# A change to a kernel

A Trainium2 kernel in raw Bass. Each change is traced through the code before it is run; then its result is given, and at the end why.

## The inputs

From the reference program:

~~~python
D_MODEL = 1024
BATCH = 1
SEQ = 256
DEPTH = 2
DEC_BATCH = 8
DEC_SEQ = 4
PAST_LEN = 2048
PAGE_SIZE = 128
N_MIXERS = 2
N_A_LAYERS = (DEPTH + 1) // 2
N_B_LAYERS = DEPTH // 2
D_RNN = D_MODEL
N_RG_BLOCKS = 16
RG_BLOCK = D_RNN // N_RG_BLOCKS
RG_CONV_W = 4
RG_C = 8.0
D_CONV = D_MODEL
CONF_CONV_W = 31
N_KEYS = 128
N_EXPERTS = N_KEYS * N_KEYS
N_RHEADS = 8
D_KEY = 256
D_HALF = D_KEY // 2
TOPK = 16
EXPERT_BLOCK = 128
EPS = 1e-6
kernel_name = 'hawk_conformer_peer_hybrid_step'
~~~

The reference program's inputs, by name, type and shape:

~~~text
x_prompt: float32 [1, 256, 1024]
x_sample: float32 [8, 4, 1024]
state_rglru_h: float32 [1, 8, 1024]
state_rglru_conv: float32 [1, 8, 3, 1024]
state_conformer_conv: float32 [1, 8, 30, 1024]
norm_mix: float32 [2, 1024]
norm_ffn: float32 [2, 1024]
norm_final: float32 [1024]
rg_w_in: float32 [1, 1024, 2048]
rg_conv_w: float32 [1, 4, 1024]
rg_conv_b: float32 [1, 1024]
rg_w_a: float32 [1, 16, 64, 64]
rg_b_a: float32 [1, 1024]
rg_w_i: float32 [1, 16, 64, 64]
rg_b_i: float32 [1, 1024]
rg_lambda: float32 [1, 1024]
rg_w_out: float32 [1, 1024, 1024]
cf_w_pw1: float32 [1, 1024, 2048]
cf_b_pw1: float32 [1, 2048]
cf_dw_w: float32 [1, 31, 1024]
cf_dw_b: float32 [1, 1024]
cf_ln_g: float32 [1, 1024]
cf_ln_b: float32 [1, 1024]
cf_w_pw2: float32 [1, 1024, 1024]
cf_b_pw2: float32 [1, 1024]
peer_w_q: float32 [2, 1024, 2048]
peer_sub_keys: float32 [2, 8, 2, 128, 128]
peer_u: float32 [2, 16384, 1024]
peer_v: float32 [2, 16384, 1024]
~~~

## The kernel

This version passes the check below. Parts that the changes do not touch are left out, as marked.

~~~python
from contextlib import ExitStack
import concourse.bass as bass
from concourse import mybir
ALU = mybir.AluOpType
ACT = mybir.ActivationFunctionType
AX_X = mybir.AxisListType.X
F32 = mybir.dt.float32
F32R = mybir.dt.float32r
BF16 = mybir.dt.bfloat16
U32 = mybir.dt.uint32
P = 128
D = 1024
CH = D // P
TP = 256
NSEQ, SL = 8, 4
TS = NSEQ * SL
T = TP + TS
RG_W, CF_W = 4, 31
SIDE_TAPS = 14
HEADS, KEYS, TOPK = 8, 128, 16
GROUPS = 2 * HEADS
PICKS = HEADS * TOPK
EPS = 1e-6
RG_C = 8.0
LOWEST = -3.0e38
DEPTH = 2
SLOTS = 4
LANDS = 2
LEAD = 3
HELD = 90
HS = 38
BLOCKS = ((0, HS), (HS, HELD), (HELD, HELD + HS))
IN0, IN_N = 0, 16
OUT0, OUT_N = 16, 8
Q0, Q_N = 24, 16
UA0 = 40
STREAM_V = ((104, 1), (136, 3), (232, 1), (264, 1))
HT = 64
def stream_u(e):
    k = e - HT
    return UA0 + e if k < 0 else 136 + 3 * (k // 2) + 1 + k % 2
def stream_v(e, half):
    start, stride = STREAM_V[2 * (e // HT) + half]
    return start + stride * (e % HT // 2)
def layer_slabs():
    slabs = [("IN", r, r - IN0) for r in range(IN_N)]
    slabs += [("OUT", r, r - OUT0) for r in range(OUT0, OUT0 + OUT_N)]
    slabs += [("Q", r, r - Q0) for r in range(Q0, Q0 + Q_N)]
    slabs += [("U", stream_u(e), e) for e in range(HELD)]
    parts = (("V", 0, 1, 0), ("V", 0, 0, 1), ("U", 2), ("V", 1, 0, 1), ("V", 1, 1, 2),
             ("V", 2, 1, 2), ("V", 2, 0, 3))
    for part in parts:
        lo, hi = BLOCKS[part[1]]
        if part[0] == "U":
# ... lines 55 to 58 left out
LAYER = layer_slabs()
SLABS = len(LAYER)
TOTAL = DEPTH * SLABS
PASSES = 4
PASS_HALF = (1, 0, 1, 0)
PASS_ENDS = [max(r for r, s in enumerate(LAYER) if s[0] == "V" and s[3] == p) for p in range(PASSES)]
PASS_STARTS = [min(r for r, s in enumerate(LAYER) if s[0] == "V" and s[3] == p) for p in range(PASSES)]
V_AT = [r for r, s in enumerate(LAYER) if s[0] == "V"]
V_INDEX = {r: i for i, r in enumerate(V_AT)}
U_INDEX = {r: i for i, r in enumerate(r for r, s in enumerate(LAYER) if s[0] == "U")}
PAIRS = len(V_INDEX)
RAW = 6
POOL_END = 46
BY_POOL = [n % SLABS < POOL_END and not LEAD <= n % SLABS < Q0 + RAW + LEAD for n in range(TOTAL)]
GTOK = (12, 8, 12)
GCH = [T // t for t in GTOK]
GATE0 = [sum(GCH[:b]) for b in range(len(BLOCKS))]
GATES = sum(GCH)
ROUTED = 77
def gate_schedule():
    at = []
    for b in range(len(BLOCKS)):
        kind = [(s[0], s[2] // HELD * 2 + (s[2] % HELD >= HS)) if s[0] in "UV" else None for s in LAYER]
        made = max(r for r, k in enumerate(kind) if k == ("U", b))
        first = ROUTED if b == 0 else made + 1
        last = min(r for r, k in enumerate(kind) if k == ("V", b)) - 4
        if b == 1:
            first = min(r for r, k in enumerate(kind) if k == ("V", 0))
        room = [1.5 if LAYER[r][0] == "V" else 2.3 for r in range(first, last + 1)]
        total, done, r = sum(room), 0.0, first - 1
        for c in range(GCH[b]):
            while done <= total * c / GCH[b] and r < last:
                r += 1
                done += room[r - first]
            at.append(r)
    return at
ONEHOTS_AT = gate_schedule()
LATE = (4, 5, 6, 7, 0, 1, 2, 3)
USE_IN, USE_Q, USE_U, USES = 0, 8, 8 + (Q_N - RAW) // 2, 8 + (Q_N - RAW) // 2 + 64
X_OUT, X_ALL = 8, 8 + 4 * PASSES
SUM_MIX, SUM_FFN, SUM_PIVOT, SUM_MEAN, SUM_VAR, SUM_FINAL = (0, 2), (1, 6), 3, 4, 5, 7
SQ_ACT = {0: 4, 1: 12, 2: 16, 5: 24, 6: 32, 7: 36}
SQ_DVE = {0: 4, 2: 5, 7: 6}
SRC_LRU, SRC_FFN, SRC_FINAL = 0, (CH, 2 * CH), 3 * CH
PIVOT = 4
PUB_MIX, PUB_OUT, PUB_RAW, PUB_FFN = (0, 4), (1, 5), (2, 6), (3, 7)
READS = 2 * (CH - 1)
CF_STORES = 1 + CH
TERMS = 3
SCORED = 9
ADDED = 5
TURN_AT = (74, 75)
EXP_AT = (55, 68, 74)
PICKS_AT = (75, 76)
COLS, _n = {}, 0
for _name, _w in (("norm_mix", 16), ("norm_ffn", 16), ("norm_final", 8), ("rg_conv_w", 32),
                  ("rg_conv_b", 8), ("rg_b_a", 8), ("rg_b_i", 8), ("rg_lambda", 8),
                  ("cf_b_pw1", 16), ("cf_dw_w", CF_W * 8), ("cf_dw_b", 8), ("cf_ln_g", 8),
                  ("cf_ln_b", 8), ("cf_b_pw2", 8), ("state_h", 64), ("state_conv", 192)):
    COLS[_name] = _n
    _n += _w
NCOL = _n
EXT = TP + RG_W - 1 + NSEQ * (SL + RG_W - 1)
EXT_S = TP + RG_W - 1
ZEXT = TP + CF_W - 1 + NSEQ * (SL + CF_W - 1)
ZEXT_S = TP + CF_W - 1
ZROW = SL + CF_W - 1
def build(nc, x0, stream, cols_d, keys_d, blocks_d, cstate_d, y_d, h_d, rgc_d, cfp_d, cfs_d):
    with ExitStack() as ctx:
        def sb(name, shape, dt=F32):
            return ctx.enter_context(nc.sbuf_tensor(name, shape, dt))
        def sem(name):
            return ctx.enter_context(nc.semaphore(name))
# ... lines 132 to 149 left out
        rg_last = sb("rg_last", [P, CH, 1 + NSEQ, RG_W - 1])
        flat = hidden[:, :, :].rearrange("p a t -> p (a t)")
        def view(base, lo, *dims):
            n = 1
            for d in dims:
                n *= d
            v = base[:, lo:lo + n]
            names = "abcd"[:len(dims)]
            if len(dims) > 1:
                v = v.rearrange(f"p ({' '.join(names)}) -> p {' '.join(names)}",
                                **dict(zip(names, dims)))
            return v
        CT = CH * T
        gate = view(flat, 0, CH, T)
        xc = view(flat, CT, CH, T)
        r_h = view(flat, 2 * CT, CH, T)
        i_g = view(flat, 3 * CT, CH, T)
        a_g = view(flat, 4 * CT, CH, T)
        u_g = view(flat, 5 * CT, CH, T)
        ext = view(flat, 6 * CT, CH, EXT)
        z_ext = view(flat, 0, CH, ZEXT)
        wide_w = view(flat, 60 * T, CH, SL, ZROW)
        CV0 = CH * ZEXT
        cv = view(flat, CV0, CH, T)
        sq_cf = view(flat, CV0 + CT, CH, T)
        glu_gate = view(flat, CV0 + 2 * CT, 2, T)
        pivot = view(flat, CV0 + 2 * CT + 2 * T, T)
        mean = view(flat, CV0 + 2 * CT + 3 * T, T)
        var = view(flat, CV0 + 2 * CT + 4 * T, T)
        half_in = view(flat, CV0 + 2 * CT + 5 * T, T)
        Q_SLOT, TOP_SLOT, SCORE_SLOT = 16, 44, 48
        q_t = view(flat, Q_SLOT * T, GROUPS, T)
        TOPS = (2 * GROUPS + 4) * TOPK
        scores = [view(flat, SCORE_SLOT * T + u * GROUPS * KEYS, (GROUPS, GROUPS, 4)[u], KEYS) for u in range(3)]
        top_v = [view(flat, TOP_SLOT * T + u * GROUPS * TOPK, (GROUPS, GROUPS, 4)[u], TOPK) for u in range(3)]
        top_i = [view(flat, TOP_SLOT * T + TOPS + u * GROUPS * TOPK, (GROUPS, GROUPS, 4)[u], TOPK).bitcast(U32)
                 for u in range(3)]
        CAND_SLOT, SQ_SLOT = 64, 82
        picks_tok = view(flat, (CAND_SLOT + 8) * T, 2, 3, PICKS)
        picks_smp = view(flat, (CAND_SLOT + 11) * T, 3, TS)
        picks = view(flat, (CAND_SLOT + 12) * T, 3, T)
        B, C, E = 0, 2048, 4096
        work_f = work[:, :]
        work_b = work[:, :].bitcast(BF16)
        sq = view(flat, SQ_SLOT * T, CH, T)
        keys = view(work_f, B, GROUPS, KEYS)
        blocks = view(work_f, C, 2, CH, P)
        cstate = view(work_f, C, CH, NSEQ, CF_W - 1)
        conv_prod = view(work_f, E, NSEQ, SL, ZROW)
        diag = view(flat, CAND_SLOT * T, SIDE_TAPS, P)
        cv_side = view(work_f, C, 2, 2, TP)
        cand = [view(flat, CAND_SLOT * T, h, TOPK * TOPK) for h in (HEADS, HEADS, 2)]
        best = [view(work_f, E, h, TOPK) for h in (HEADS, HEADS, 2)]
        pos = [view(work_f, E + 128, h, TOPK).bitcast(U32) for h in (HEADS, HEADS, 2)]
        pos_ab = [view(work_f, E + 256, 2, h, TOPK).bitcast(U32) for h in (HEADS, HEADS, 2)]
        pos_f = [view(work_b, 2 * (E + 512), h, 2, TOPK) for h in (HEADS, HEADS, 2)]
        top_f = [view(work_b, 2 * (E + 640), 2 * h, TOPK, 2) for h in (HEADS, HEADS, 2)]
        hot = [view(work_b, 2 * C, 2 * h, TOPK, TOPK) for h in (HEADS, HEADS, 2)]
        iota_rep = view(work_b, 2 * (E + 896), KEYS, 2)
        picks_b = view(work_b, 2 * (E + 1024), 2, T)
        gate_terms = view(work_b, 2 * (E + 1312), TERMS, T)
        iota_a = view(work_b, 2 * (E + 1744), TOPK, TOPK)
        def onehot_views(b, buf):
            base, tok, n = 2 * (C, B)[buf], GTOK[b], BLOCKS[b][1] - BLOCKS[b][0]
            j = view(work_b, base, tok // 2, KEYS, 2)
            mask = view(work_b, base + tok * KEYS, tok // 2, n, 2)
            terms = [view(work_b, base + tok * (KEYS + (k + 1) * n), tok // 2, n, 2) for k in range(TERMS)]
            assert tok * (KEYS + (TERMS + 1) * n) <= 4096
            return j, mask, terms
        ps = ctx.enter_context(nc.psum_tensor("ps", [P, 8, 512], F32))
        LIN, NORM, GBANK, ACC = 0, 2, 2, 4
        SMP_BANK = 7
        def score_bank(u):
            return 2 + u % 5
        def out_bank(n):
            return (LIN, LIN + 1, ACC)[n % 3]
        def pair_bank(n):
            return (LIN, LIN + 1, 6, 7)[n % 4]
        def gate_bank(j):
            return (2, 3, 5, 6, 7)[j % 5]
        landed = [sem(f"landed_{k}") for k in range(LANDS)]
        w_hi_ready = sem("w_hi_ready")
        lo_by_pool = sem("lo_by_pool")
        lo_by_dve = sem("lo_by_dve")
        slab_used = sem("slab_used")
        evacuated = [sem("evacuated_0"), sem("evacuated_1")]
        acc_done = sem("acc_done")
        x_in = [sem("x_in_0"), sem("x_in_1")]
        loaded = sem("loaded")
        loaded_l = sem("loaded_l")
        consts_ready = sem("consts_ready")
        x_updated = sem("x_updated")
        sq_act = sem("sq_act")
        sq_dve = sem("sq_dve")
        summed = sem("summed")
        sq_added = sem("sq_added")
        table_ready = sem("table_ready")
        std_ready = sem("std_ready")
        src_ready = sem("src_ready")
        silu_ready = sem("silu_ready")
        act_hi_ready = sem("act_hi_ready")
        act_lo_ready = sem("act_lo_ready")
        act_read = sem("act_read")
        raw_read = sem("raw_read")
        prefix_ready = sem("prefix_ready")
        tap_first = sem("tap_first")
        gelu_ready = sem("gelu_ready")
        conv_done = sem("conv_done")
        block_done = sem("block_done")
        block_read = sem("block_read")
        decay_exp = sem("decay_exp")
        decay_ready = sem("decay_ready")
        lru_act = sem("lru_act")
        lru_dve = sem("lru_dve")
        scored = sem("scored")
        scores_copied = sem("scores_copied")
        tops_read = sem("tops_read")
        best_ready = sem("best_ready")
        exp_ready = sem("exp_ready")
        picks_ready = sem("picks_ready")
        picks_turned = sem("picks_turned")
        picks_copied = sem("picks_copied")
        onehots_ready = sem("onehots_ready")
        expanded = sem("expanded")
        gated = sem("gated")
        g_hi_ready = sem("g_hi_ready")
        g_lo_ready = sem("g_lo_ready")
        step = sem("step")
        glu_ready = sem("glu_ready")
        wide_ready = sem("wide_ready")
        gate_scaled = sem("gate_scaled")
        diag_ready = sem("diag_ready")
        tap_added = sem("tap_added")
        taps_read = sem("taps_read")
        side_ready = sem("side_ready")
        cv_ready = sem("cv_ready")
        centred = sem("centred")
        var_ready = sem("var_ready")
        scaled = sem("scaled")
        stored = sem("stored")
# ... lines 290 to 292 left out
        def pairs(v):
            return v.rearrange("p a (n two) -> p a n two", two=2)
        def per_token(v, shape):
            return v.rearrange("p (a two) -> p a two", two=2).unsqueeze(2).to_broadcast(shape)
        def of_token(v, t):
            return v[:, t // 2, :, t % 2]
        def col(name, c, n=1):
            return cols[:, COLS[name] + c:COLS[name] + c + n]
        def lo_ready(n):
            made = BY_POOL[:n + 1].count(BY_POOL[n])
            return (lo_by_pool if BY_POOL[n] else lo_by_dve), made
        def slots_of(r):
            e = LAYER[r][2] % HELD
            return slice(e, e + (1 if LAYER[r][0] == "U" else 2))
        def block_of(r):
            e = LAYER[r][2]
            return 2 * (e // HELD) + (e % HELD >= HS)
        @block.sync
        def _(sp):
            for n in range(TOTAL):
                if n >= LANDS:
                    ready, count = lo_ready(n - LANDS)
                    sp.wait_ge(ready, count)
                place = n // SLABS * SLABS + LAYER[n % SLABS][1]
                sp.dma_start(land[:, n % LANDS, :], stream[place]).then_inc(landed[n % LANDS], 16)
                if n == 0:
                    sp.dma_start(cols[:, :], cols_d).then_inc(loaded, 16)
                if n == 1:
                    for half in range(2):
                        h4 = slice(4 * half, 4 * half + 4)
                        sp.dma_start(x[:, h4, :], x0[:, h4, :]).then_inc(x_in[half], 16)
                for c in range(CH):
                    if n == SLABS + IN0 + 2 * c + 8:
                        sp.wait_ge(glu_ready, c + 1)
                        sp.dma_start(cfs_d[:, c], z_ext[:, c, ZEXT_S:ZEXT].rearrange(
                            "p (s w) -> p s w", s=NSEQ)[:, :, SL:]).then_inc(stored, 16)
                if n == SLABS + OUT0 + OUT_N:
                    sp.wait_ge(glu_ready, CH)
                    sp.dma_start(cfp_d, z_ext[:, :, ZEXT_S - (CF_W - 1):ZEXT_S]).then_inc(stored, 16)
                if n == LANDS:
                    sp.wait_ge(consts_ready, 3)
                    for m in range(2):
                        for b in range(2):
                            sp.dma_start(blocks[64 * b:64 * b + 64, m, :, 64 * b:64 * b + 64],
                                         blocks_d[m, b]).then_inc(loaded_l, 16)
                    sp.dma_start(keys, keys_d[0]).then_inc(loaded_l, 16)
            for c in range(CH):
                sp.wait_ge(src_ready, SRC_FINAL + c + 1)
                sp.dma_start(y_d[:, c, :], sq[:, c, :]).then_inc(stored, 16)
            sp.wait_ge(stored, 16 * (CH + CF_STORES))
            sp.wait_ge(states_out, 32)
        @block.gpsimd
        def _(pool):
            nc.gpsimd.memset(ones[:, :], 1.0).then_inc(consts_ready, 1)
            nc.gpsimd.memset(ident[:, :], 0.0).then_inc(consts_ready, 1)
            nc.gpsimd.memset(blocks, 0.0).then_inc(consts_ready, 1)
            nc.gpsimd.iota(iota[:, :], pattern=[[1, KEYS]], base=0, channel_multiplier=0,
                           allow_small_or_imprecise_dtypes=True).then_inc(consts_ready, 1)
            pool.wait_ge(consts_ready, 4)
            nc.gpsimd.affine_select(out=ident[:, :], in_=ident[:, :], compare_op=ALU.not_equal,
                                    fill=1.0, base=0, pattern=[[-1, P]],
                                    channel_multiplier=1).then_inc(consts_ready, 1)
            def wide_weights():
                pool.wait_ge(slab_used, max(r for r in V_AT if block_of(r) == 1) + 1)
                pool.wait_ge(loaded, 16)
                nc.gpsimd.memset(wide_w, 0.0).then_inc(wide_ready, 1)
                pool.wait_ge(wide_ready, 1)
                taps = cols[:, COLS["cf_dw_w"]:COLS["cf_dw_w"] + CF_W * CH].rearrange("p (k c) -> p c k", c=CH)
                for t in range(SL):
                    nc.gpsimd.tensor_copy(wide_w[:, :, t, t:t + CF_W], taps).then_inc(wide_ready, 1)
            for n in range(TOTAL):
                if BY_POOL[n]:
                    k = n % SLOTS
                    pool.wait_ge(w_hi_ready, n + 1)
                    nc.gpsimd.tensor_tensor(w_lo[:, k, :], land[:, n % LANDS, :], w_hi[:, k, :].bitcast(F32),
                                            ALU.subtract).then_inc(lo_by_pool, 1)
                if n == POOL_END - 1:
                    wide_weights()
        @block.scalar
        def _(act):
            def tap_diagonals(c):
                for k in range(SIDE_TAPS):
                    if c:
                        act.wait_ge(tap_added, SIDE_TAPS * (c - 1) + k + 1)
                    nc.scalar.activation(diag[:, k, :], ident[:, :], ACT.Copy,
                                         scale=col("cf_dw_w", k * CH + c)).then_inc(diag_ready, 1)
            def side_taps(c):
                act.wait_ge(glu_ready, c + 1)
                if c >= 2:
                    act.wait_ge(cv_ready, c - 1)
                for s in range(2):
                    k = SIDE_TAPS + s
                    w, src = col("cf_dw_w", k * CH + c), z_ext[:, c, k:k + TP]
                    if s:
                        ins = nc.scalar.activation(cv_side[:, c % 2, s, :], src, ACT.Copy, scale=w)
                    else:
                        ins = nc.scalar.activation(cv_side[:, c % 2, s, :], src, ACT.Identity, scale=w,
                                                   bias=col("cf_dw_b", c))
                ins.then_inc(side_ready, 1)
            def split(n):
                if n >= TOTAL:
                    return
                m = n % SLOTS
                act.wait_ge(landed[n % LANDS], 16 * (n // LANDS) + 16)
                if n >= SLOTS:
                    act.wait_ge(slab_used, n - SLOTS + 1)
                nc.scalar.copy(w_hi[:, m, :], land[:, n % LANDS, :]).then_inc(w_hi_ready, 1)
            def square(c, x_count):
                act.wait_ge(x_updated, x_count)
                nc.scalar.activation(sq[:, c, :], x[:, c, :], ACT.Square).then_inc(sq_act, 1)
            def root(n):
                act.wait_ge(summed, n + 1)
                nc.scalar.activation(rstd[:, :], ps[:, NORM, 0:T], ACT.Sqrt, bias=EPS,
                                     scale=1.0 / D).then_inc(std_ready, 1)
            def raw_hi(c, name, c0):
                nc.scalar.activation(act_hi[:, c, :], x[:, c, :], ACT.Copy,
                                     scale=col(name, c0 + c)).then_inc(act_hi_ready, 1)
            def publish(ready, base):
                for c in range(CH):
                    act.wait_ge(ready, base + c + 1)
                    nc.scalar.copy(act_hi[:, c, :], sq[:, c, :]).then_inc(act_hi_ready, 1)
            def layer(L):
                base = L * SLABS
                use = L * USES
                def used(r):
                    act.wait_ge(slab_used, base + r + 1)
                if L:
                    for c in range(4):
                        act.wait_ge(x_updated, X_ALL * L - 3 + c)
                        raw_hi(c, "norm_mix", CH)
                    for c in range(4):
                        square(c, X_ALL * L - 3 + c)
                else:
# ... lines 426 to 435 left out
                    nc.scalar.activation(rstd[:, 0:1], ones[:, 0:1], ACT.Sqrt, bias=EPS,
                                         scale=1.0 / D).then_inc(table_ready, 1)
                    split(2)
                    act.wait_ge(table_ready, 1)
                if L == 0:
                    for n in range(IN_N):
                        split(base + IN0 + n + LEAD)
                        if n == 0:
                            root(SUM_MIX[0])
                        if n < CH:
# ... lines 446 to 448 left out
                            act.wait_ge(evacuated[n % 2], use + USE_IN + n // 2 + 1)
                            w, b = col("rg_conv_w", c), col("rg_conv_b", c)
                            nc.scalar.activation(xc[:, c, 0:TP], ext[:, c, 0:TP], ACT.Identity, bias=b, scale=w)
                            nc.scalar.activation(
                                xc[:, c, TP:T].rearrange("p (s w) -> p s w", s=NSEQ),
                                ext[:, c, EXT_S:EXT].rearrange("p (s w) -> p s w", s=NSEQ)[:, :, 0:SL],
                                ACT.Identity, bias=b, scale=w).then_inc(tap_first, 1)
                        if 4 <= n < 4 + CH:
                            k = n - 4
                            for m, (dst, bias) in enumerate(((r_h, "rg_b_a"), (i_g, "rg_b_i"))):
                                act.wait_ge(block_done, 2 * k + m + 1)
                                nc.scalar.activation(dst[:, k, :], ps[:, gate_bank(2 * k + m), 0:T], ACT.Sigmoid,
                                                     bias=col(bias, k)).then_inc(block_read, 1)
                        if 5 <= n < 5 + CH:
                            k = n - 5
# ... lines 464 to 466 left out
                            nc.scalar.activation(u_g[:, k, :], r_h[:, k, :], ACT.Tanh,
                                                 scale=decay[:, 1, k:k + 1]).then_inc(lru_act, 1)
                        if n in (12, 13):
                            for k in range(4 * (n - 12), 4 * (n - 12) + 4):
                                nc.scalar.activation(a_g[:, k, :], r_h[:, k, :], ACT.Exp,
                                                     scale=decay[:, 0, k:k + 1]).then_inc(lru_act, 1)
                        if n == 14:
                            for half in range(2):
# ... lines 475 to 483 left out
                else:
                    for n in range(IN_N):
                        split(base + IN0 + n + LEAD)
                        if n % 2:
                            tap_diagonals(n // 2)
# ... lines 489 to 493 left out
                        nc.scalar.activation(glu_gate[:, c % 2, :], glu_gate[:, c % 2, :], ACT.Sigmoid,
                                             bias=col("cf_b_pw1", CH + c)).then_inc(evacuated[0], 1)
                        if c == CH - 1:
                            act.wait_ge(summed, SUM_PIVOT + 1)
                            nc.scalar.activation(pivot, ps[:, ACC, 0:T], ACT.Copy,
                                                 scale=1.0 / (PIVOT * P)).then_inc(std_ready, 1)
                        if c:
                            side_taps(c - 1)
# ... lines 502 to 505 left out
                    act.wait_ge(summed, SUM_MEAN + 1)
                    nc.scalar.activation(mean, ps[:, ACC, 0:T], ACT.Copy,
                                         scale=1.0 / D).then_inc(std_ready, 1)
                    act.wait_ge(var_ready, 1)
                    nc.scalar.activation(rstd[:, :], var, ACT.Sqrt, bias=EPS).then_inc(std_ready, 1)
                    for c in range(CH):
                        act.wait_ge(scaled, c + 1)
                        nc.scalar.activation(sq[:, c, :], cv[:, c, :], ACT.Silu,
                                             bias=col("cf_ln_b", c),
                                             scale=col("cf_ln_g", c)).then_inc(silu_ready, 1)
                        act.wait_ge(silu_ready, c + 1)
                        nc.scalar.copy(act_hi[:, c, :], sq[:, c, :]).then_inc(act_hi_ready, 1)
                def raw_ffn(c):
                    if c < CH - 1:
                        act.wait_ge(act_read, READS * L + c + 1)
                    else:
                        act.wait_ge(x_updated, X_ALL * L + X_OUT)
                    raw_hi(c, "norm_ffn", L * CH)
                for n in range(OUT_N):
                    if n == OUT_N - 1:
                        raw_ffn(0)
                        raw_ffn(1)
                    split(base + OUT0 + n + LEAD)
                    if n:
                        square(n - 1, X_ALL * L + n)
# ... lines 531 to 533 left out
                def scores_out(b):
                    for u in (2 * b, 2 * b + 1):
                        act.wait_ge(scored, SCORED * L + u + 1)
                        nc.scalar.copy(scores[u % 2][:, 4 * b:4 * b + 4, :].rearrange("p g k -> p (g k)"),
                                       ps[:, score_bank(u), :]).then_inc(scores_copied, 1)
                    if b == 3:
                        act.wait_ge(scored, SCORED * (L + 1))
                        nc.scalar.copy(scores[2].rearrange("p g k -> p (g k)"),
                                       ps[:, SMP_BANK, :]).then_inc(scores_copied, 1)
                for n in range(Q_N):
                    split(base + Q0 + n + LEAD)
                    if n == 0:
                        root(SUM_FFN[L])
# ... lines 547 to 621 left out
        def _(pe):
            def column_sum(src, ready, count, bank, chunks=CH):
                for c in range(chunks):
                    pe.wait_ge(ready, count + c + 1)
                    mm = nc.tensor.matmul(ps[:, bank, 0:T], ones[:, :], src[:, c, :],
                                          start=(c == 0), stop=(c == chunks - 1))
                mm.then_inc(summed, 1)
            def sum_chunk(c, start, stop):
                return nc.tensor.matmul(ps[:, NORM, 0:T], ones[:, :], sq[:, c, :], start=start, stop=stop)
            def late_sum(n, early):
                if early:
                    pe.wait_ge(sq_dve, SQ_DVE[n])
                    for c in range(4, CH):
                        sum_chunk(c, c == 4, False)
                else:
                    for c in range(4):
                        pe.wait_ge(sq_act, SQ_ACT[n] - 3 + c)
                        mm = sum_chunk(c, False, c == 3)
                    mm.then_inc(summed, 1)
            def three_terms(out, wsl, slot, hi, lo, start, stop):
                nc.tensor.matmul(out, w_hi[:, slot, wsl], hi, start=start, stop=False)
                nc.tensor.matmul(out, w_lo[:, slot, wsl], hi, start=False, stop=False)
                return nc.tensor.matmul(out, w_hi[:, slot, wsl], lo, start=False, stop=stop)
# ... lines 645 to 664 left out
                def term(ii, c):
                    return three_terms(ps[:, ACC + c, 0:T], slice(ii * 512 + c * P, ii * 512 + c * P + P), m,
                                       g_hi[:, ring + ii, :], g_lo[:, ring + ii, :],
                                       first and ii == 0, last and ii == 1)
# ... lines 669 to 682 left out
            def expand(L, b, c):
                g = GATES * L + GATE0[b] + c
                pe.wait_ge(onehots_ready, g + 1)
                if g >= 2:
                    pe.wait_ge(gated, g - 1)
                j, mask, terms = onehot_views(b, g % 2)
                n = BLOCKS[b][1] - BLOCKS[b][0]
                for t in range(GTOK[b]):
                    for k in range(TERMS):
                        mm = nc.tensor.matmul(ps[:, GBANK + g % 2, t * n:(t + 1) * n], of_token(j, t),
                                              of_token(terms[k], t), start=(k == 0), stop=(k == TERMS - 1))
                mm.then_inc(expanded, 1)
            def conv_taps(c):
                pe.wait_ge(glu_ready, c + 1)
                if c >= 2:
                    pe.wait_ge(taps_read, c - 1)
                for k in range(SIDE_TAPS):
                    pe.wait_ge(diag_ready, SIDE_TAPS * c + k + 1)
                    nc.tensor.matmul(ps[:, NORM + c % 2, 0:TP], diag[:, k, :], z_ext[:, c, k:k + TP],
                                     start=(k == 0), stop=(k == SIDE_TAPS - 1)).then_inc(tap_added, 1)
            def gate_blocks(c):
                if c == 0:
                    pe.wait_ge(loaded_l, 16 * 5)
                pe.wait_ge(conv_done, c + 1)
                for m in range(2):
                    j = 2 * c + m
                    if j >= 5:
                        pe.wait_ge(block_read, j - 4)
                    nc.tensor.matmul(ps[:, gate_bank(j), 0:T], blocks[:, m, c, :], xc[:, c, :],
                                     start=True, stop=True).then_inc(block_done, 1)
# ... lines 713 to 747 left out
            def turn_picks(L, u):
                pe.wait_ge(consts_ready, 5)
                pe.wait_ge(picks_ready, 3 * L + u + 1)
                pe.wait_ge(scores_copied, SCORED * (L + 1))
                for kind in range(3):
                    mm = nc.tensor.transpose(ps[:, ACC + u, kind * P:kind * P + P], picks_tok[:, u, kind, :],
                                             ident[:, :])
                mm.then_inc(picks_turned, 1)
# ... lines 756 to 845 left out
        def _(dve):
            steps = [0]
            V = nc.vector
            def did(ins):
                steps[0] += 1
                ins.then_inc(step, 1)
            def settle():
                dve.wait_ge(step, steps[0])
            def invert(n):
                dve.wait_ge(std_ready, n + 1)
                did(V.reciprocal(rstd[:, :], rstd[:, :]))
                settle()
            def raw_lo(c, name, c0, published, order=range(CH)):
                dve.wait_ge(act_hi_ready, published * CH + order.index(c) + 1)
                V.scalar_tensor_tensor(out=act_lo[:, c, :], in0=x[:, c, :], scalar=col(name, c0 + c),
                                       in1=act_hi[:, c, :].bitcast(F32), op0=ALU.mult,
                                       op1=ALU.subtract).then_inc(act_lo_ready, 1)
            def normed(name, c0, chunks=range(CH)):
                for c in chunks:
                    V.scalar_tensor_tensor(out=sq[:, c, :], in0=x[:, c, :], scalar=col(name, c0 + c),
                                           in1=rstd[:, :], op0=ALU.mult,
                                           op1=ALU.mult).then_inc(src_ready, 1)
            def publish(n, chunks=range(CH)):
                for c in chunks:
                    dve.wait_ge(act_hi_ready, n * CH + c + 1)
                    V.tensor_tensor(act_lo[:, c, :], sq[:, c, :], act_hi[:, c, :].bitcast(F32),
                                    ALU.subtract).then_inc(act_lo_ready, 1)
            def decay_columns():
                lam, s, e = col("rg_lambda", 0, CH), decay[:, 0, :], decay[:, 1, :]
                t = [view(work_f, E + CH * k, CH) for k in range(5)]
                did(V.tensor_scalar(t[0], lam, -1.0, None, ALU.mult))
                settle()
# ... lines 878 to 880 left out
                dve.wait_ge(decay_exp, 2)
                did(V.tensor_scalar(t[1], e, 2.0, None, ALU.add))
                settle()
                did(V.reciprocal(t[2], t[1]))
# ... lines 885 to 890 left out
                for odd in range(17, 1, -2):
                    settle()
                    did(V.scalar_tensor_tensor(out=t[3], in0=t[3], scalar=1.0 / odd, in1=t[2],
                                               op0=ALU.add, op1=ALU.mult))
                settle()
                did(V.scalar_tensor_tensor(out=t[4], in0=t[3], scalar=1.0, in1=t[1],
                                           op0=ALU.add, op1=ALU.mult))
                did(V.tensor_scalar(t[2], t[0], 0.0, None, ALU.max))
                settle()
                did(V.scalar_tensor_tensor(out=t[3], in0=t[4], scalar=2.0, in1=t[2],
                                           op0=ALU.mult, op1=ALU.add))
                settle()
                did(V.tensor_scalar(decay[:, 0, :], t[3], -RG_C, None, ALU.mult))
                V.tensor_scalar(decay[:, 1, :], t[3], RG_C, None, ALU.mult).then_inc(decay_ready, 1)
            def seqs(v):
                return v.rearrange("p (s w) -> p s w", s=NSEQ)
            def rg_mixer():
                def evacuate(n):
                    c, out = n % CH, ps[:, out_bank(n), 0:T]
                    dve.wait_ge(slab_used, IN0 + n + 1)
                    if n < CH:
                        V.tensor_tensor(ext[:, c, RG_W - 1:EXT_S], out[:, 0:TP], rstd[:, 0:TP], ALU.mult)
                        ins = V.tensor_tensor(seqs(ext[:, c, EXT_S:EXT])[:, :, RG_W - 1:], seqs(out[:, TP:T]),
                                              seqs(rstd[:, TP:T]), ALU.mult)
                    else:
                        ins = V.tensor_tensor(gate[:, c, :], out, rstd[:, :], ALU.mult)
                    ins.then_inc(evacuated[n % 2], 1)
                def conv(c):
                    dve.wait_ge(tap_first, c + 1)
                    for k in range(1, RG_W):
                        w = col("rg_conv_w", k * CH + c)
                        did(V.scalar_tensor_tensor(out=xc[:, c, 0:TP], in0=ext[:, c, k:k + TP], scalar=w,
                                                   in1=xc[:, c, 0:TP], op0=ALU.mult, op1=ALU.add))
                        ins = V.scalar_tensor_tensor(
                            out=seqs(xc[:, c, TP:T]), in0=seqs(ext[:, c, EXT_S:EXT])[:, :, k:k + SL], scalar=w,
                            in1=seqs(xc[:, c, TP:T]), op0=ALU.mult, op1=ALU.add)
                        if k == RG_W - 1:
                            ins.then_inc(conv_done, 1)
# ... lines 929 to 932 left out
                def squares(half):
                    h4 = slice(4 * half, 4 * half + 4)
                    dve.wait_ge(lru_act, CH + 4 * (half + 1))
                    did(V.tensor_tensor(tmp[:, h4, :], a_g[:, h4, :], a_g[:, h4, :], ALU.mult))
                    settle()
                    V.scalar_tensor_tensor(out=u_g[:, h4, :], in0=tmp[:, h4, :], scalar=1.0,
                                           in1=u_g[:, h4, :], op0=ALU.add,
                                           op1=ALU.mult).then_inc(lru_dve, 1)
                for n in range(IN_N - 1):
                    if n >= 13:
                        squares(n - 13)
                    split_lo(IN0 + n + LEAD)
                    if n == 0:
                        invert(SUM_MIX[0])
# ... lines 947 to 956 left out
                for c in range(CH):
                    V.tensor_copy(rg_last[:, c, 1:, :],
                                  seqs(ext[:, c, EXT_S:EXT])[:, :, SL:]).then_inc(states_ready, 1)
                h0 = col("state_h", 0, 64).rearrange("p (c s) -> p c s", c=CH)
                carry = view(work_f, E, CH, NSEQ)
                a_first = a_g[:, :, TP:T].rearrange("p c (s w) -> p c s w", s=NSEQ)[:, :, :, 0]
                u_first = u_g[:, :, TP:T].rearrange("p c (s w) -> p c s w", s=NSEQ)[:, :, :, 0]
                for half in range(2):
# ... lines 965 to 968 left out
                    settle()
                    did(V.tensor_tensor(u_first[:, h4, :], u_first[:, h4, :], carry[:, h4, :], ALU.add))
                    did(V.memset(a_first[:, h4, :], 0.0))
                    did(V.memset(a_g[:, h4, 0:1], 0.0))
                    settle()
                    did(V.tensor_tensor_scan(r_h[:, h4, :].rearrange("p c t -> p (c t)"),
                                             a_g[:, h4, :].rearrange("p c t -> p (c t)"),
                                             u_g[:, h4, :].rearrange("p c t -> p (c t)"),
                                             0.0, ALU.mult, ALU.add))
                    if half == 0:
                        split_lo(OUT0 + 2)
# ... lines 980 to 989 left out
            def conformer():
                def gate_in(c):
                    dve.wait_ge(slab_used, SLABS + IN0 + 2 * c + 1)
                    if c >= 2:
                        dve.wait_ge(evacuated[1], USES + USE_IN + c - 1)
                    V.tensor_tensor(glu_gate[:, c % 2, :], ps[:, pair_bank(2 * c), 0:T], rstd[:, :],
                                    ALU.mult).then_inc(gate_scaled, 1)
                def glu(c):
                    dve.wait_ge(slab_used, SLABS + IN0 + 2 * c + 2)
                    if c:
                        dve.wait_ge(evacuated[1], USES + USE_IN + c)
                    did(V.tensor_tensor(half_in, ps[:, pair_bank(2 * c + 1), 0:T], rstd[:, :], ALU.mult))
                    settle()
                    dve.wait_ge(evacuated[0], USES + USE_IN + c + 1)
                    b = col("cf_b_pw1", c)
                    V.scalar_tensor_tensor(out=z_ext[:, c, CF_W - 1:ZEXT_S], in0=half_in[:, 0:TP],
                                           scalar=b, in1=glu_gate[:, c % 2, 0:TP],
                                           op0=ALU.add, op1=ALU.mult).then_inc(glu_ready, 1)
                    V.scalar_tensor_tensor(
                        out=seqs(z_ext[:, c, ZEXT_S:ZEXT])[:, :, CF_W - 1:],
                        in0=seqs(half_in[:, TP:T]), scalar=b, in1=seqs(glu_gate[:, c % 2, TP:T]),
                        op0=ALU.add, op1=ALU.mult).then_inc(evacuated[1], 1)
                def tap(c, k, dst, add):
                    return V.scalar_tensor_tensor(out=dst, in0=z_ext[:, c, k:k + TP],
                                                  scalar=col("cf_dw_w", k * CH + c), in1=add,
                                                  op0=ALU.mult, op1=ALU.add)
                def conv(c):
                    dve.wait_ge(glu_ready, c + 1)
                    dve.wait_ge(evacuated[1], USES + USE_IN + c + 1)
                    shape = [P, NSEQ, SL, ZROW]
                    did(V.tensor_tensor(conv_prod, seqs(z_ext[:, c, ZEXT_S:ZEXT]).unsqueeze(2).to_broadcast(shape),
                                        wide_w[:, c, :, :].unsqueeze(1).to_broadcast(shape), ALU.mult))
                    products = steps[0]
                    dve.wait_ge(side_ready, c + 1)
                    first, second = cv_side[:, c % 2, 0, :], cv_side[:, c % 2, 1, :]
                    side = range(SIDE_TAPS + 2, SIDE_TAPS + 8)
                    for k in side:
                        dst = (first, second)[k % 2]
                        if k - side[0] >= 2:
                            dve.wait_ge(step, steps[0] - 1)
                        did(tap(c, k, dst, dst))
                    dve.wait_ge(step, products)
                    did(V.tensor_reduce(seqs(cv[:, c, TP:T]), conv_prod, AX_X, ALU.add))
                    if c < CH - 1:
                        split_lo(SLABS + IN0 + 2 * c + 3 + LEAD)
                    dve.wait_ge(tap_added, SIDE_TAPS * (c + 1))
                    settle()
                    k = side[-1] + 1
                    tap(c, k, cv[:, c, 0:TP], ps[:, NORM + c % 2, 0:TP]).then_inc(taps_read, 1)
                    did(V.tensor_tensor(first, first, second, ALU.add))
                    did(V.tensor_scalar(cv[:, c, TP:T], cv[:, c, TP:T], col("cf_dw_b", c), None, ALU.add))
                    dve.wait_ge(taps_read, c + 1)
                    for k in range(k + 1, CF_W):
                        if k == CF_W - 2 and c + 2 < CH:
                            gate_in(c + 2)
                        dst = (first, cv[:, c, 0:TP])[k % 2]
                        dve.wait_ge(step, steps[0] - 1)
                        did(tap(c, k, dst, dst))
                    settle()
                    V.tensor_tensor(cv[:, c, 0:TP], cv[:, c, 0:TP], first, ALU.add).then_inc(cv_ready, 1)
                def centre(c):
                    dve.wait_ge(std_ready, SUM_PIVOT + 1)
                    dve.wait_ge(cv_ready, c + 1)
                    V.tensor_tensor(cv[:, c, :], cv[:, c, :], pivot, ALU.subtract).then_inc(centred, 1)
                split_lo(SLABS + IN0 + LEAD)
                invert(SUM_MIX[1])
                gate_in(0)
                split_lo(SLABS + IN0 + 1 + LEAD)
                dve.wait_ge(wide_ready, 1 + SL)
                gate_in(1)
                glu(0)
                for c in range(CH):
                    if c < CH - 1:
                        split_lo(SLABS + IN0 + 2 * c + 2 + LEAD)
                    if c < CH - 1:
                        glu(c + 1)
                    conv(c)
                    if c > PIVOT:
                        for k in range(3 * (c - PIVOT - 1), min(3 * (c - PIVOT), c + 1)):
                            centre(k)
                dve.wait_ge(std_ready, SUM_MEAN + 1)
                did(V.tensor_tensor(var, mean, mean, ALU.mult))
                settle()
                dve.wait_ge(summed, SUM_VAR + 1)
                V.scalar_tensor_tensor(out=var, in0=ps[:, ACC + 1, 0:T], scalar=1.0 / D, in1=var,
                                       op0=ALU.mult, op1=ALU.subtract).then_inc(var_ready, 1)
                def level(c):
                    did(V.tensor_tensor(cv[:, c, :], cv[:, c, :], mean, ALU.subtract))
# ... lines 1078 to 1089 left out
            def add_projection(L):
                for n in range(OUT_N):
                    if n < OUT_N - 1:
                        split_lo(L * SLABS + OUT0 + n + LEAD)
                    else:
                        raw_lo(0, "norm_ffn", L * CH, PUB_RAW[L])
                        raw_lo(1, "norm_ffn", L * CH, PUB_RAW[L])
                    dve.wait_ge(slab_used, L * SLABS + OUT0 + n + 1)
                    bias = 0.0 if L == 0 else col("cf_b_pw2", n)
                    V.scalar_tensor_tensor(out=x[:, n, :], in0=ps[:, out_bank(n), 0:T], scalar=bias,
                                           in1=x[:, n, :], op0=ALU.add, op1=ALU.add).then_inc(x_updated, 1)
                    if 2 <= n < 2 + ADDED:
                        c = n - 1
                        dve.wait_ge(sq_act, SQ_ACT[SUM_FFN[L]] - CH + c + 1)
                        if ADDED * L + c > 1:
                            dve.wait_ge(sq_added, ADDED * L + c - 1)
                        V.tensor_tensor(sq[:, 0, :], sq[:, 0, :], sq[:, c, :], ALU.add).then_inc(sq_added, 1)
                for c in range(2, CH):
                    raw_lo(c, "norm_ffn", L * CH, PUB_RAW[L])
                    if c == 4:
                        split_lo(L * SLABS + OUT0 + OUT_N - 1 + LEAD)
            def split_lo(n):
                if n >= TOTAL or BY_POOL[n]:
                    return
                k = n % SLOTS
                dve.wait_ge(w_hi_ready, n + 1)
                V.tensor_tensor(w_lo[:, k, :], land[:, n % LANDS, :], w_hi[:, k, :].bitcast(F32),
                                ALU.subtract).then_inc(lo_by_dve, 1)
# ... lines 1118 to 1136 left out
            def second_level(L, u, next_lo):
                H = cand[u].shape[1]
# ... lines 1139 to 1144 left out
                ins = V.tensor_tensor(cd.rearrange("p h (a b) -> p h a b", a=TOPK),
                                      tv[:, :, 0, :].unsqueeze(3).to_broadcast([P, H, TOPK, TOPK]),
                                      tv[:, :, 1, :].unsqueeze(2).to_broadcast([P, H, TOPK, TOPK]), ALU.add)
                if u == 2:
                    ins.then_inc(tops_read, 1)
# ... lines 1150 to 1200 left out
                for width in (8, 4, 2):
                    did(V.tensor_tensor(ht[:, :, 0:width, :], ht[:, :, 0:width, :],
                                        ht[:, :, width:2 * width, :], ALU.add))
                    settle()
                did(V.tensor_tensor(
                    out[:, 0:2, :].rearrange("p s (h k) -> p h s k", h=H),
                    ht[:, :, 0, :].rearrange("p (h s) k -> p h s k", s=2),
                    ht[:, :, 1, :].rearrange("p (h s) k -> p h s k", s=2), ALU.add))
                next_lo()
            def soften(L, u):
                H = cand[u].shape[1]
                out = picks_tok[:, u, 2, :] if u < 2 else picks_smp[:, 2, :]
                gates, total = out.rearrange("p (h k) -> p h k", h=H), head_sum[:, u * HEADS:u * HEADS + H]
                dve.wait_ge(exp_ready, 3 * L + u + 1)
                did(V.tensor_reduce(total, gates, AX_X, ALU.add))
                settle()
                did(V.reciprocal(total, total))
                settle()
                V.tensor_tensor(gates, gates, total.unsqueeze(2).to_broadcast([P, H, TOPK]),
                                ALU.mult).then_inc(picks_ready, 1)
            def onehots(L, b, c):
# ... lines 1222 to 1227 left out
                for out, keys_of, kind, n in ((mask, iota_rep[:, lo:hi, :], 0, hi - lo), (j, iota_rep, 1, KEYS)):
                    shape = [P, GTOK[b] // 2, n, 2]
                    did(V.tensor_tensor(out, keys_of.unsqueeze(1).to_broadcast(shape),
                                        per_token(picks_b[:, kind, tok], shape), ALU.is_equal))
                dve.wait_ge(step, steps[0] - 1)
                shape = [P, GTOK[b] // 2, hi - lo, 2]
                for k in range(TERMS):
                    ins = V.tensor_tensor(terms[k], mask, per_token(gate_terms[:, k, tok], shape), ALU.mult)
                ins.then_inc(onehots_ready, 1)
            def apply(L, b, c):
                g = GATES * L + GATE0[b] + c
                lo, hi = BLOCKS[b]
                if c == 0:
                    for k in range(2):
                        dve.wait_ge(evacuated[k], L * USES + USE_U + hi // 2)
                dve.wait_ge(expanded, g + 1)
                tok = hidden[:, lo % HELD:lo % HELD + hi - lo, c * GTOK[b]:(c + 1) * GTOK[b]]
                V.tensor_tensor(tok, ps[:, GBANK + g % 2, 0:GTOK[b] * (hi - lo)].rearrange(
                    "p (t i) -> p i t", t=GTOK[b]), tok, ALU.mult).then_inc(gated, 1)
            def add_acc(L, p):
                for c in range(4):
                    if c < 3:
                        dve.wait_ge(acc_done, 3 * (PASSES * L + p) + c + 1)
                    else:
                        dve.wait_ge(slab_used, SLABS * L + PASS_ENDS[p] + 1)
                    dst = x[:, 4 * PASS_HALF[p] + c, :]
                    V.tensor_tensor(dst, ps[:, ACC + c, 0:T], dst, ALU.add).then_inc(x_updated, 1)
                    if L == 0 and p == PASSES - 1:
                        for k in (() if c == 0 else (c - 1,) if c < 3 else (2, 3)):
                            raw_lo(k, "norm_mix", CH, PUB_MIX[1], LATE)
            def peer(L):
                base = L * SLABS
                def raw_q(n):
                    dve.wait_ge(slab_used, base + Q0 + n + 1)
                    V.tensor_tensor(q_t[:, n, :], ps[:, out_bank(n), 0:T], rstd[:, :],
                                    ALU.mult).then_inc(raw_read, 1)
# ... lines 1264 to 1275 left out
                def next_lo():
                    split_lo(lo_next[0])
                    lo_next[0] += 1
                def some_lo():
                    skipped[0] += 1
                    if skipped[0] % 4 == 0:
                        next_lo()
# ... lines 1283 to 1370 left out
def _columns(v):
    return v.reshape(-1, CH, P).transpose(2, 0, 1).reshape(P, -1)
def _linear_slabs(w):
    return w.reshape(CH, P, -1, P).transpose(2, 1, 0, 3).reshape(-1, P, D)
def _layer_slabs(np, w_in, order, w_out, w_q, u, v):
    w_in = _linear_slabs(w_in)[order]
    u = u.reshape(P, P, CH, P).transpose(0, 3, 2, 1).reshape(2, HT, P, D)
    v = v.reshape(2, HT // 2, 2, P, 2, 512).transpose(0, 4, 1, 3, 2, 5).reshape(2, 2, HT // 2, P, D)
    mix = np.concatenate([v[0, 1][:, None], u[1].reshape(HT // 2, 2, P, D)], axis=1).reshape(-1, P, D)
    return [w_in, _linear_slabs(w_out), _linear_slabs(w_q), u[0], v[0, 0], mix, v[1, 0], v[1, 1]]
def kernel(**inputs):
# ... lines 1382 to 1386 left out
    first = list(range(CH))
# ... lines 1388 to 1413 left out
    args = [nc.dram_tensor(f"{k}_dram", v.shape, f32, kind="ExternalInput").ap() for k, v in arrays.items()]
    outs = {"y_t": (P, CH, T), "h_t": (P, CH, 1 + NSEQ), "rgc_t": (P, CH, 1 + NSEQ, RG_W - 1),
            "cfp_t": (P, CH, CF_W - 1), "cfs_t": (P, CH, NSEQ, CF_W - 1)}
    args += [nc.dram_tensor(f"{k}_dram", v, f32, kind="ExternalOutput").ap() for k, v in outs.items()]
# ... lines 1418 to 1427 left out
~~~

## The check

Each version is built for the chip and then run in the instruction-level simulator with its race detector on. The run must end, and the outputs must be finite and agree with the reference within bounds. A version can fail by a data race, a semaphore race, a deadlock, NaN or inf, wrong values, a read of memory that it has not written, or a refusal by the build. The simulator fills memory that was never written with NaN and refuses most reads of bytes that still belong to an earlier tile.

## Change 1, to the kernel above

~~~diff
--- before.py
+++ after.py
@@ -16,7 +16,7 @@
 TS = NSEQ * SL
 T = TP + TS
 RG_W, CF_W = 4, 31
-SIDE_TAPS = 14
+SIDE_TAPS, POOL_TAPS = 10, 5
 HEADS, KEYS, TOPK = 8, 128, 16
 GROUPS = 2 * HEADS
 PICKS = HEADS * TOPK
@@ -197,7 +197,7 @@
         cstate = view(work_f, C, CH, NSEQ, CF_W - 1)
         conv_prod = view(work_f, E, NSEQ, SL, ZROW)
         diag = view(flat, CAND_SLOT * T, SIDE_TAPS, P)
-        cv_side = view(work_f, C, 2, 2, TP)
+        cv_side = view(work_f, C, 2, 3, TP)
         cand = [view(flat, CAND_SLOT * T, h, TOPK * TOPK) for h in (HEADS, HEADS, 2)]
         best = [view(work_f, E, h, TOPK) for h in (HEADS, HEADS, 2)]
         pos = [view(work_f, E + 128, h, TOPK).bitcast(U32) for h in (HEADS, HEADS, 2)]
@@ -253,6 +253,8 @@
         raw_read = sem("raw_read")
         prefix_ready = sem("prefix_ready")
         tap_first = sem("tap_first")
+        pool_tap = sem("pool_tap")
+        pool_summed = sem("pool_summed")
         gelu_ready = sem("gelu_ready")
         conv_done = sem("conv_done")
         block_done = sem("block_done")
@@ -360,6 +362,16 @@
                 taps = cols[:, COLS["cf_dw_w"]:COLS["cf_dw_w"] + CF_W * CH].rearrange("p (k c) -> p c k", c=CH)
                 for t in range(SL):
                     nc.gpsimd.tensor_copy(wide_w[:, :, t, t:t + CF_W], taps).then_inc(wide_ready, 1)
+            def pool_taps(c):
+                pool.wait_ge(side_ready, c + 1)
+                third = cv_side[:, c % 2, 2, :]
+                for i in range(POOL_TAPS):
+                    k = SIDE_TAPS + 3 + i
+                    if i:
+                        pool.wait_ge(pool_tap, (POOL_TAPS - 1) * c + i)
+                    nc.gpsimd.scalar_tensor_tensor(
+                        out=third, in0=z_ext[:, c, k:k + TP], scalar=col("cf_dw_w", k * CH + c), in1=third,
+                        op0=ALU.mult, op1=ALU.add).then_inc(pool_tap if i < POOL_TAPS - 1 else pool_summed, 1)
             for n in range(TOTAL):
                 if BY_POOL[n]:
                     k = n % SLOTS
@@ -368,6 +380,9 @@
                                             ALU.subtract).then_inc(lo_by_pool, 1)
                 if n == POOL_END - 1:
                     wide_weights()
+                if n == SLABS + LEAD - 1:
+                    for c in range(CH):
+                        pool_taps(c)
         @block.scalar
         def _(act):
             def tap_diagonals(c):
@@ -380,7 +395,7 @@
                 act.wait_ge(glu_ready, c + 1)
                 if c >= 2:
                     act.wait_ge(cv_ready, c - 1)
-                for s in range(2):
+                for s in range(3):
                     k = SIDE_TAPS + s
                     w, src = col("cf_dw_w", k * CH + c), z_ext[:, c, k:k + TP]
                     if s:
@@ -1021,8 +1036,8 @@
                                         wide_w[:, c, :, :].unsqueeze(1).to_broadcast(shape), ALU.mult))
                     products = steps[0]
                     dve.wait_ge(side_ready, c + 1)
-                    first, second = cv_side[:, c % 2, 0, :], cv_side[:, c % 2, 1, :]
-                    side = range(SIDE_TAPS + 2, SIDE_TAPS + 8)
+                    first, second, third = (cv_side[:, c % 2, s, :] for s in range(3))
+                    side = range(SIDE_TAPS + 3 + POOL_TAPS, SIDE_TAPS + 9 + POOL_TAPS)
                     for k in side:
                         dst = (first, second)[k % 2]
                         if k - side[0] >= 2:
@@ -1037,7 +1052,11 @@
                     k = side[-1] + 1
                     tap(c, k, cv[:, c, 0:TP], ps[:, NORM + c % 2, 0:TP]).then_inc(taps_read, 1)
                     did(V.tensor_tensor(first, first, second, ALU.add))
+                    joined = steps[0]
                     did(V.tensor_scalar(cv[:, c, TP:T], cv[:, c, TP:T], col("cf_dw_b", c), None, ALU.add))
+                    dve.wait_ge(step, joined)
+                    dve.wait_ge(pool_summed, c + 1)
+                    did(V.tensor_tensor(first, first, third, ALU.add))
                     dve.wait_ge(taps_read, c + 1)
                     for k in range(k + 1, CF_W):
                         if k == CF_W - 2 and c + 2 < CH:
~~~

### Trace

1. The diff, hunk by hunk.
   - `SIDE_TAPS` goes from 14 to 10, and `POOL_TAPS = 5` is new.
   - `cv_side` grows from `2, 2, TP` to `2, 3, TP` in `work`. `diag` shrinks with `SIDE_TAPS`.
   - Semaphores `pool_tap` and `pool_summed` are new.
   - Pool gains `pool_taps(c)`, which reads `z_ext`, `cols` and `third` and writes `third`. It is called for all chunks at `n == SLABS + LEAD - 1`.
   - ScalarE `side_taps` makes three products instead of two.
   - DVE `conv` names `third`, moves `side`, and adds `third` into `first` after a wait on `joined` and `pool_summed`.

2. Does each of the 31 taps count once?
   - PE takes k = 0..9 from `for k in range(SIDE_TAPS)`.
   - ScalarE takes 10, 11 and 12 (`k = SIDE_TAPS + s`).
   - Pool takes `SIDE_TAPS + 3 + i` = 13..17.
   - `side` is `range(18, 24)`, so DVE takes 18..23. The PSUM tap is k = 24, and the last loop is 25..30.
   - The total is 10+3+5+6+1+6 = 31, with none repeated. The bias enters once, with the `Identity` at s = 0.

3. Does the parity of `dst` still fit? k = 18 picks `(first, second)[0]` = `first`, and 19 picks `second`. After k = 24 writes `cv`, k = 25 picks `(first, cv)[1]` = `cv`, and 26 picks `first`. Even values again go to `first`. The `gate_in` trigger `k == CF_W - 2` is 29, inside 25..30, so it still fires once for each c below 6. The parity closes.

4. Space in `work`.
   - `cv_side` starts at C = 2048 and holds 2*3*256 = 1536 floats, so it ends at 3584. `conv_prod` starts at E = 4096, and `keys` ends at 2048, so neither is touched.
   - `cstate` spans 2048..3967 (8*8*30 = 1920). The new bytes are 3072..3583, which belong to `cstate` chunks 4 to 6. Could a chunk be overwritten before it is copied to `z_ext`?
   - The copying lines are left out. The old view already covered chunks 0 to 3 and part of 4 by the time c = 1 was written. A copy made just before each chunk's use would already have lost chunks 2 to 4. The printed lines show nothing later that reads `cstate`.
   - `diag` shrinks inside its old range.

5. PE and the diagonals. ScalarE waits `tap_added >= SIDE_TAPS * (c - 1) + k + 1`; for c = 1, k = 0 that is 1, the matmul of chunk 0's tap 0. PE waits `diag_ready >= SIDE_TAPS * c + k + 1`, which is 80 for c = 7, k = 9. ScalarE posts 8*10 = 80. DVE waits `tap_added >= 10 * (c + 1)`, also 80 at the end. `start` at k = 0 and `stop` at k = 9 keep one group per chunk in bank `NORM + c % 2`.

6. Pool's first read of `third`. ScalarE writes slots 0, 1 and 2, then posts once through `ins.then_inc(side_ready, 1)`, where `ins` is now the s = 2 activation. The Trainium skill describes the ScalarE queue as strict FIFO, so the last activation is the right one to carry the increment. Pool waits `side_ready >= c + 1`, so `third` is written under that name before tap 13 reads it. DVE waits for the same value.

7. Pool's reads of `z_ext` and `cols`. The taps read columns 13..272 up to 17..272 (k to k+255). Columns from 30 on come from `glu`, whose write posts `glu_ready`. ScalarE waits `glu_ready >= c + 1` before it produces `side_ready`, so the order reaches Pool. Columns 13..29 are the prefix, whose writer is left out. PE reads from column 0 behind `glu_ready` and `diag_ready`, and ScalarE follows `glu_ready` too. `cols` was covered by `pool.wait_ge(loaded, 16)` in `wide_weights`.

8. The chain on Pool. i = 0 has no wait of its own beyond `side_ready`. For c = 0, i = 1..4 wait 1, 2, 3, 4, and i = 0..3 post to `pool_tap`. For c = 1, i = 1 waits 4+1 = 5, which needs chunk 1's first tap. For c = 7, i = 4 waits 32, and 4*8 = 32 are posted. The fifth tap posts `pool_summed`, 8 in all. The skill warns that consecutive Pool instructions are no barrier between cores; each dependent pair here has a completion wait. Each new semaphore has one producing engine.

9. Reuse of `third`. ScalarE at c = 2 waits `cv_ready >= 1`, which is the end of chunk 0. DVE posts it after reading `third`, itself behind `pool_summed >= 1`. So Pool's accesses of buffer 0 are finished before it is rewritten. Chunk 7 reuses buffer 1 after `cv_ready >= 6`, which is chunk 5. The same chain covers later overwriting of `z_ext`.

10. DVE's new add.
    - Let J be the step of `first + second`. `joined` = J, the sample bias add is J+1, and the `third` add is J+2. `dve.wait_ge(step, joined)` orders the read of `first`, and `pool_summed` orders `third`.
    - k = 25 waits J+1 and writes `cv`, whose last writer is closed by the `taps_read` wait. It becomes J+3.
    - k = 26 reads and writes `first` and waits `steps[0] - 1` = J+2, exactly the new add. k = 27 waits J+3, its own predecessor on `cv`. The final `settle()` covers both chains.

11. Can Pool's block on eight chunks deadlock the rest? `BY_POOL` is true for residues 0..2 and 33..45. At n = SLABS+2 Pool has already made its third low part of layer 1. The next one it owes is SLABS+33, whose high part ScalarE splits in the Q loop, after the conformer. SP waits for it only at n = SLABS+35. All slabs of the IN and OUT phases are split by DVE. `side_ready` 1..8 needs ScalarE and `cv_ready`, and `cv_ready` needs `pool_summed` of chunks Pool has already been released for. No cycle forms. `wide_weights` ran earlier, at n = 45.

12. Legality. `scalar_tensor_tensor` on Pool takes a `[P, 1]` fp32 scalar and two fp32 SBUF tensors, and writes SBUF. No operand is in PSUM, which Pool cannot reach. All start at partition 0. `out` equals `in1` elementwise, with no shift. Does Pool accept this opcode? The skill gives Pool `tensor_tensor` and `tensor_copy`; about this two-operator form on Pool the Trainium skill does not say. The kernel itself uses it only on DVE. This stays the one open risk, and it would show as a build refusal. `ACT.Copy` with a column scale is a form already used for s = 1.

13. Weighing. Tap coverage, parity, counts, reuse, space and progress all close. The riskiest new access is Pool's in-place update of `third` against ScalarE's rewrite two chunks later. It is closed by `dve.wait_ge(pool_summed, c + 1)` together with `act.wait_ge(cv_ready, c - 1)`. The remaining doubt is whether the build takes the Pool instruction, and no printed line refuses it. The forecast is a pass, with a build refusal as the main alternative.

Verdict before the run: it passes the check (chance of passing: 60 in 100).

### Result

The version was refused by the build.

~~~text
ValueError: I-1336: Engine Pool is invalid for TensorScalarPtr instruction. Must be DVE. A scalar_tensor_tensor runs only on the Vector engine (DVE), and the compiler refuses the program. Use nc.vector.scalar_tensor_tensor
  line 1437, in kernel: build(nc, *args)
  line 346, in build: @block.gpsimd
  line 385, in _: pool_taps(c)
  line 372, in pool_taps: nc.gpsimd.scalar_tensor_tensor(
~~~

## Trying a fix

Step 12 named this risk: line 372 issues `nc.gpsimd.scalar_tensor_tensor`, which the build's message for I-1336 confines to DVE. Pool needs another form for taps 13..17: a `tensor_tensor` product with the broadcast column, then a `tensor_tensor` add, using 256 floats that `diag` gave up.

~~~diff
--- before.py
+++ after.py
@@ -198,4 +198,5 @@
         conv_prod = view(work_f, E, NSEQ, SL, ZROW)
         diag = view(flat, CAND_SLOT * T, SIDE_TAPS, P)
+        pool_prod = view(flat, CAND_SLOT * T + SIDE_TAPS * P, TP)
         cv_side = view(work_f, C, 2, 3, TP)
         cand = [view(flat, CAND_SLOT * T, h, TOPK * TOPK) for h in (HEADS, HEADS, 2)]
@@ -365,12 +366,18 @@
             def pool_taps(c):
                 pool.wait_ge(side_ready, c + 1)
+                if c:
+                    pool.wait_ge(pool_summed, c)
                 third = cv_side[:, c % 2, 2, :]
+                chain = (2 * POOL_TAPS - 1) * c
                 for i in range(POOL_TAPS):
                     k = SIDE_TAPS + 3 + i
                     if i:
-                        pool.wait_ge(pool_tap, (POOL_TAPS - 1) * c + i)
-                    nc.gpsimd.scalar_tensor_tensor(
-                        out=third, in0=z_ext[:, c, k:k + TP], scalar=col("cf_dw_w", k * CH + c), in1=third,
-                        op0=ALU.mult, op1=ALU.add).then_inc(pool_tap if i < POOL_TAPS - 1 else pool_summed, 1)
+                        pool.wait_ge(pool_tap, chain + 2 * i)
+                    nc.gpsimd.tensor_tensor(pool_prod, z_ext[:, c, k:k + TP],
+                                            col("cf_dw_w", k * CH + c).to_broadcast([P, TP]),
+                                            ALU.mult).then_inc(pool_tap, 1)
+                    pool.wait_ge(pool_tap, chain + 2 * i + 1)
+                    nc.gpsimd.tensor_tensor(third, third, pool_prod, ALU.add).then_inc(
+                        pool_tap if i < POOL_TAPS - 1 else pool_summed, 1)
             for n in range(TOTAL):
                 if BY_POOL[n]:
~~~

In `pool_taps` Pool now issues only `tensor_tensor`. Each chunk posts 9 to `pool_tap` and 1 to `pool_summed`, and each instruction waits for its predecessor, across chunks too. `pool_prod` occupies floats 1280..1535 of the old 1792-float `diag`, so space is unchanged; `side_ready` passes on ScalarE's ordering. The remaining risks are the broadcast column on Pool and a second fault, such as the `cstate` overlap of the wider `cv_side`. A pass is likelier. Chance of passing: 77 in 100.

The patched version passed the check.

The pass confirms that Pool takes `tensor_tensor` with a broadcast column and with `ALU.mult`, and that taps 13..17 stay on Pool. It does not isolate `pool.wait_ge(pool_summed, c)`, and the patched version was not run on a chip. The patch cures the fault for the check. It gives up the fused form, ten instructions per chunk for five, and one `pool_prod` leaves no product to overlap an add. No other printed Pool call needs mending.

## Why change 1 failed

The build's message supplies the rule: the fused two-operator form belongs to the Vector engine. The rule is tied to opcode and engine. Memory, shape, dtype and semaphore values play no part, so the first such call, with `c` = 0 and `i` = 0, is enough. Before the change every printed fused call was a `V.` call, and Pool's arithmetic on slabs was a plain `tensor_tensor`.

On a chip. The build refuses this version, so no program exists and nothing reaches a chip.

The trace in hindsight. Step 12 opens with a false sentence: it states which operands `scalar_tensor_tensor` takes on Pool, but the build refuses the form there whatever its operands. The step also went wrong in how it weighed its own finding. It asked "Does Pool accept this opcode?", noted that the kernel uses the fused form only on DVE, and called this "the one open risk". Step 13 then closed on "no printed line refuses it", treating missing evidence as acceptance. In the printed code every `scalar_tensor_tensor` before the change is a `V.` call, while Pool runs `memset`, `iota`, `affine_select`, `tensor_copy` and `tensor_tensor`. That is strong evidence against the call, though not proof; the rule itself is in the message.

Step 4 reasoned about the `cstate` copies without seeing them, since those lines are left out. The patched version keeps the same `cv_side` layout and passes, so the check found no fault in that overlap. Step 7 gives a wrong range: tap 13 reads columns 13..268, not 13..272. Step 11 says that DVE splits all slabs of the IN and OUT phases, but by `BY_POOL` the slabs 0 to 2 are Pool's; DVE makes the low parts of 3 to 32. Neither slip bears on the refusal.

The counts in steps 2, 5, 8 and 10 recount correctly. The failing version never ran. The patched version keeps the tap ranges, the waits of `conv` and the reuse of `third`, and its pass bears those out; step 8's `pool_tap` counts belong to the refused chain and were not run.

To carry over. When a change moves work to another engine, check the exact instruction form against what that engine is shown to accept before tracing semaphores. A `scalar_tensor_tensor` on Pool is refused, while a plain `tensor_tensor` multiply or add of fp32 SBUF operands that start at partition 0 builds there.
